# A change to a kernel

A Trainium2 kernel in raw Bass. Each change is traced through the code before it is run; then its result is given, and at the end why.

## The inputs

From the reference program:

~~~python
D_MODEL = 1024
BATCH = 1
SEQ = 256
DEPTH = 1
D_MIX = D_MODEL
HEAD_DIM = 64
D_ATTN = D_MIX // 2
N_Q_HEADS = D_ATTN // HEAD_DIM
N_KV_HEADS = 2
Q_PER_KV = N_Q_HEADS // N_KV_HEADS
WINDOW = 128
BLOCK = WINDOW
D_SSM = D_MIX - D_ATTN
SSM_GROUP = 16
N_SSM_GROUPS = D_SSM // SSM_GROUP
STATE = 64
D_KV = N_KV_HEADS * HEAD_DIM
D_IN = D_ATTN + 2 * D_KV + D_SSM
D_FF = ((8 * D_MODEL // 3 + 127) // 128) * 128
N_MOD = 9
EPS = 1e-6
DEPTH_2 = 2
RMS_EPS = 1e-6
D_FF_2 = 2816
MACARON_WEIGHT = 0.5
N_EVEN = (DEPTH_2 + 1) // 2
N_ODD = DEPTH_2 // 2
POOL_WIDTH = D_MODEL // 2
POOL_GROUPS = 4
POOL_GROUP_DIM = POOL_WIDTH // POOL_GROUPS
POOL_WINDOWS = (2, 4, 8, 16)
HYENA_WIDTH = D_MODEL // 2
HYENA_ORDER = 2
HYENA_SHORT_CONV = 3
HYENA_POS_DIM = 33
HYENA_FILTER_HIDDEN = 64
HYENA_FAST_DECAY_PCT = 0.3
HYENA_SLOW_DECAY_PCT = 1.5
HYENA_DECAY_TARGET = 1e-2
EVEN_IN_WIDTH = POOL_WIDTH + (HYENA_ORDER + 1) * HYENA_WIDTH
EVEN_OUT_WIDTH = POOL_WIDTH + HYENA_WIDTH
def setup_inputs(seed=0):
    out = dict(first_inputs(seed))
    for name, value in second_inputs(seed + 1).items():
        if name != "x":
            out[name + "_2"] = value
    return out
def setup_inputs(seed=0):
    import zlib
    import numpy as np
    out = dict(_drawn_inputs(seed))
    spreads = {}
    factors = {'g_pre_ff1': 3.622,
     'g_post_ff1': 4.798,
     'ssm_a_re': 8.0,
     'ssm_log_step': 2.886,
     'ssm_b_re': 3.159,
     'ssm_b_im': 3.277,
     'ssm_c_re': 3.066,
     'ssm_c_im': 3.217,
     'ssm_b_glu': 8.0,
     'g_attn_out': 2.694,
     'g_ssm_out': 3.086,
     'g_pre_ff2': 3.872,
     'g_post_ff2': 5.959,
     'pool_scale_2': 3.084,
     'mla_q_norm_g_2': 8.0,
     'mla_kv_norm_g_2': 8.0}
    for name, (base, spread) in spreads.items():
        noise = np.random.default_rng([zlib.crc32(name.encode()), seed]).standard_normal(out[name].shape)
        drawn = base * np.exp(spread * noise) if base else spread * noise
        out[name] = __import__('jax').numpy.asarray(drawn.astype(out[name].dtype))
    for name, factor in factors.items():
        out[name] = (out[name] * factor).astype(out[name].dtype)
    return out
~~~

## The kernel

This version passes the check below. Parts that the changes do not touch are left out, as marked.

~~~python
import math
from contextlib import ExitStack
import numpy as np
import concourse.bass as bass
from concourse import mybir
F32 = mybir.dt.float32
F32R = mybir.dt.float32r
I32 = mybir.dt.int32
ALU = mybir.AluOpType
ACT = mybir.ActivationFunctionType
AX = mybir.AxisListType
P = 128
D = 1024
KT = D // P
SEQ = 256
# ... lines 16 to 38 left out
FIRST = {}
# ... lines 40 to 45 left out
for _name, _n in (("c", 8), ("b_ada", 72), ("g_pre", 24), ("norm_g", 48), ("pool_scale", 4),
                  ("conv_b", 12), ("conv_w", 36), ("bias", 8), ("g_attn", 4), ("g_ssm", 4),
# ... lines 48 to 59 left out
def build_program(nc, panels, ada, cols, rows, sinks, ssm_mats, skip, tables, pool_mats, rope, near,
                  pool_w, decay, mlp_w, feats, x_in, out, spectrum, last_stage):
    ctx = ExitStack()
    with ctx:
# ... lines 64 to 67 left out
        X = sb("X", [P, MT, D])
# ... lines 69 to 71 left out
        h_hi = sb("h_hi", [P, KT, SEQ], F32R)
        h_lo = sb("h_lo", [P, KT, SEQ], F32R)
# ... lines 74 to 94 left out
        h32 = region(2048, KT, SEQ)
# ... lines 96 to 116 left out
        def col(name, i=0, n=1):
            at, _ = COLS[name]
            return C[:, at + i:at + i + n]
        bank = [ctx.enter_context(nc.psum_tensor(f"bank{i}", [P, 512], F32)) for i in range(8)]
# ... lines 121 to 139 left out
        def split_hi(act, g0, i=0):
# ... lines 141 to 144 left out
            act.activation(w_hi[:, slot, :], raw[:, slot, :], ACT.Copy).then_inc(hi_ready, 1)
        def split_lo(dve, g0, i=0):
            slot = g0 % RING
            dve.wait_ge(hi_ready, g0 + 1 + RING * i)
            dve.tensor_tensor(w_lo[:, slot, :], raw[:, slot, :], w_hi[:, slot, :].bitcast(F32),
                              ALU.subtract).then_inc(lo_ready, 1)
        def act_panels(act, first, n):
            for g in range(first, min(first + n, TOTAL)):
                split_hi(act, g)
        def dve_panels(dve, first, n):
            for g in range(first, min(first + n, TOTAL)):
                split_lo(dve, g)
# ... lines 157 to 162 left out
        def channel_product(pe, out_ap, g0, i=0, k_tiles=KT, at=0, k0=0, used=True, norm=None):
# ... lines 164 to 166 left out
            for k in range(k_tiles):
                w = slice(at + k * P, at + (k + 1) * P)
                if norm is not None:
                    pe.wait_ge(h_lo_done, KT * norm + k + 1)
                mm = product3(pe, out_ap, w_hi[:, slot, w], w_lo[:, slot, w], h_hi[:, k0 + k, :],
                              h_lo[:, k0 + k, :], k == 0, k == k_tiles - 1)
# ... lines 173 to 175 left out
        def token_quarter(pe, g0, q, xh, xl, start, stop):
            slot, m, w = g0 % RING, q // 2, quarter(q)
            t = slice(m * P, (m + 1) * P)
# ... lines 179 to 199 left out
        def last_quarter(pe, at):
            kind, n = STAGES[at]
            x = (f_hi[:, 1, :], f_lo[:, 1, :]) if kind == "ffn" else (h_hi[:, 7, :], h_lo[:, 7, :])
# ... lines 203 to 212 left out
        SS, RS, RSS, RRS = 0, 4, 6, 10
# ... lines 214 to 232 left out
        def mean_square(act, q, source, at):
            return act.activation(squares[:, q, :], source, ACT.Square, scale=D ** -0.5,
                                  accum_out=stat[:, at + q:at + q + 1])
        def quarter(q):
            return slice((q % 2) * 512, (q % 2) * 512 + 512)
# ... lines 238 to 250 left out
        def norm_act_rest(act, n):
            sc, sh = norm_scalars(n)
            for k in range(KT):
                act.wait_ge(turned, of_channel(n, k))
                if sh is not None and k in BY_ACT:
                    act.activation(h32[:, k, :], turned_out(n, k), ACT.Identity, scale=sc[:, k:k + 1],
                                   bias=sh[:, k:k + 1])
                act.activation(h_hi[:, k, :], turned_out(n, k), ACT.Identity, scale=sc[:, k:k + 1],
# ... lines 259 to 273 left out
        def row_act(act, n):
            act.wait_ge(row_product, rows_before(n) + 1)
            act.activation(rstd_row[:, :], row_bank(n)[:, 0:SEQ], ACT.Copy).then_inc(row_done, 1)
# ... lines 277 to 295 left out
        def low_dve(dve, n, order, lo=0, hi=KT):
            sc, sh = norm_scalars(n)
            for k in range(lo, hi):
                dve.wait_ge(h_hi_done, of_channel(n, k))
                ps = turned_out(n, k)
                hi_part = h_hi[:, k, :].bitcast(F32)
                if sh is None:
                    ins = dve.scalar_tensor_tensor(out=h_lo[:, k, :], in0=ps, scalar=sc[:, k:k + 1],
                                                   in1=hi_part, op0=ALU.mult, op1=ALU.subtract)
                else:
                    if k not in BY_ACT:
                        order(dve.tensor_scalar(h32[:, k, :], ps, sc[:, k:k + 1], sh[:, k:k + 1],
                                                ALU.mult, ALU.add))
                    ins = dve.tensor_tensor(h_lo[:, k, :], h32[:, k, :], hi_part, ALU.subtract)
# ... lines 310 to 312 left out
        def turn_pe(pe, n, k, m):
            tr = pe.transpose(turned_out(n, k)[:, m * P:(m + 1) * P], X[:, m, k * P:(k + 1) * P], ident[:, :])
            if m == MT - 1:
                tr.then_inc(turned, 1)
        def keep_busy(pe, to, times):
            for _ in range(times):
                pe.matmul(bank[to][:, 0:P], ones[:, :], ones[:, :], start=True, stop=True)
        def norm_turn_pe(pe, n):
            if n:
                keep_busy(pe, 7, 24)
# ... lines 323 to 329 left out
        def norm_pe(pe, n, first):
# ... lines 331 to 350 left out
            for k in range(KT):
                pe.wait_ge(h_lo_done, KT * n + k + 1)
                first(k)
                if n == 1 and k < KT - 1:
                    keep_busy(pe, 3, 1)
# ... lines 356 to 371 left out
        def ffn_pe(pe, n):
# ... lines 373 to 379 left out
            def first_up(k):
# ... lines 381 to 384 left out
                w = slice(k * P, (k + 1) * P)
                for g, out in ((base, gate_out(at, 0)), (base + 1, up_out(at, 0))):
                    mm = product3(pe, out, w_hi[:, g % RING, w], w_lo[:, g % RING, w], h_hi[:, k, :],
                                  h_lo[:, k, :], k == 0, k == KT - 1)
# ... lines 389 to 432 left out
        def ffn_act(act, n, order):
            base, s0, at = FIRST[("ffn", n)], FT * n, STAGES.index(("ffn", n))
            def hidden(f, i=0):
# ... lines 436 to 443 left out
                act.activation(f_hi[:, f % 2, :], ffn_buf[:, 2 + f % 2, :],
                               ACT.Copy).then_inc(f_hi_done, 1)
# ... lines 446 to 451 left out
            act_panels(act, base + 3, 2)
# ... lines 453 to 457 left out
            act_panels(act, base + 5, 3)
# ... lines 459 to 474 left out
            elif n == 1:
                for f in range(2, FT - 2):
                    act_panels(act, base + 3 * f + 2, 3)
# ... lines 478 to 482 left out
            for f in (FT - 2, FT - 1):
                act_panels(act, base + 3 * f + 2, 3)
                hidden(f)
            act_panels(act, base + 3 * FT + 2, 1)
        def ffn_dve(dve, n, order):
            base, s0, at = FIRST[("ffn", n)], FT * n, STAGES.index(("ffn", n))
            def hidden(f, i=0, between=None):
# ... lines 490 to 506 left out
                dve.tensor_tensor(f_lo[:, f % 2, :], ffn_buf[:, 2 + f % 2, :],
                                  f_hi[:, f % 2, :].bitcast(F32), ALU.subtract).then_inc(f_lo_done, 1)
            def tiles(lo, hi, middle=False):
                with dve.Fori(lo, hi) as i:
                    for f in (2, 3):
                        for j in range(3):
                            split_lo(dve, base + 3 * f + 2 + j, i)
# ... lines 514 to 669 left out
        def ada_first_dve(dve, order):
            dve.wait_ge(column_sums, 2)
            for j in range(2):
                order(dve.tensor_tensor(mods[:, j, :], bank[3][:, 8 * j:8 * j + 8],
                                        col("b_ada", 8 * j, 8), ALU.add))
            dve.scalar_tensor_tensor(out=pre_scale[:, 0, :], in0=mods[:, 1, :], scalar=1.0,
                                     in1=col("g_pre", 0, 8), op0=ALU.add,
# ... lines 677 to 697 left out
        def ada_middle_dve(dve, order):
            dve.wait_ge(column_sums, 6)
            for j in range(4):
                order(dve.tensor_tensor(mods[:, 2 + j, :], bank[6][:, 8 * j:8 * j + 8],
                                        col("b_ada", 8 * ADA_MIDDLE[1 + j], 8), ALU.add))
            order(dve.scalar_tensor_tensor(out=pre_scale[:, 1, :], in0=mods[:, 3, :], scalar=1.0,
                                           in1=col("g_pre", 8, 8), op0=ALU.add, op1=ALU.mult))
            dve.scalar_tensor_tensor(out=pre_scale[:, 2, :], in0=mods[:, 5, :], scalar=1.0,
                                     in1=col("g_pre", 16, 8), op0=ALU.add,
# ... lines 707 to 759 left out
        def params_exp_dve(dve, order):
            order(dve.tensor_copy(pr(T0), col("log_step", 0, 16)))
            round_off(dve, order, pr(T0), pr(T1), 1.0 / math.log(2.0), LN2_HI, LN2_LO)
            order(dve.tensor_scalar(pr(T2), pr(T0), 1.0 / 40320, None, ALU.mult))
        def params_angle_dve(dve, order):
# ... lines 765 to 771 left out
            order(dve.tensor_tensor(pr(XR), pr(DT), col("a_re", 0, 16), ALU.mult))
            order(dve.tensor_tensor(pr(YI), pr(DT), col("a_im", 0, 16), ALU.mult))
# ... lines 774 to 776 left out
        def params_rest_dve(dve, order):
# ... lines 778 to 790 left out
            are, aim = col("a_re", 0, 16), col("a_im", 0, 16)
# ... lines 792 to 801 left out
            order(dve.tensor_tensor(pr(T0), pr(T0), pr(T1), ALU.subtract))
            dve.tensor_tensor(pr(CI), pr(T0), pr(INV), ALU.mult).then_inc(params_done, 1)
        def params_act(act):
            act.wait_ge(angles_ready, 1)
            act.activation(pr(SIN), pr(YI), ACT.Sin).then_inc(angles_done, 1)
            act.activation(pr(SINH), pr(YI), ACT.Sin, scale=0.5).then_inc(angles_done, 1)
        def params_rest_act(act):
            act.activation(pr(TANH), pr(XR), ACT.Tanh, scale=0.5).then_inc(angles_done, 1)
# ... lines 810 to 813 left out
        def times_complex(pool, order, out_r, out_i, in_r, in_i, re, im):
# ... lines 815 to 818 left out
            order(pool.tensor_tensor(out_r, ta, tb, ALU.subtract))
# ... lines 820 to 823 left out
        def tables_pool(pool, order):
# ... lines 825 to 845 left out
            def double_angle(new_c, new_s):
# ... lines 847 to 849 left out
                pool.tensor_tensor(new_c, pr(T0), pr(T1), ALU.subtract)
# ... lines 851 to 860 left out
            while w < BLOCKS:
                tmp = rot_tmp[:, :, 0:w]
                new = slice(w, 2 * w)
# ... lines 864 to 866 left out
                order(pool.tensor_tensor(rc[:, :, new], rc[:, :, new], tmp, ALU.subtract))
# ... lines 868 to 875 left out
        def widen_act(act, to, source, j):
            for part in range(2):
                for g in range(2):
                    out = to[:, part, :, :].rearrange("p s (j g c) -> p s j g c", g=2, c=16)[:, :, :, g, :]
                    name = "minus_mask_n" if part and j else "mask_n"
                    act.activation(out, source[part].rearrange("p s (j c) -> p s j c", c=16), ACT.Copy,
                                   scale=col(name, g)).then_inc(map_evacuated, 1)
# ... lines 883 to 895 left out
        def near_map_act(act):
            act.wait_ge(map_in_psum, 1)
            for j in range(STEP):
                for i in range(j, STEP):
                    lag = slice(32 * (3 - i + j), 32 * (3 - i + j) + 32)
                    ins = act.activation(near_map[32 * j:32 * j + 32, :, 32 * i:32 * i + 32],
                                         bank[6][lag, :].rearrange("p (s c) -> p s c", c=32), ACT.Copy)
            ins.then_inc(map_evacuated, 1)
        def input_map_pe(pe, part):
            for r in range(4):
                n = 4 * part + r
                pe.wait_ge(map_evacuated, NEAR_MAP + max(n - 1, 0))
                for s in range(4 * r, 4 * r + 4):
                    tr = pe.transpose(bank[6 + n % 2][:, (s % 4) * P:(s % 4 + 1) * P], input_map[:, part, s, :],
                                      ident[:, :])
                tr.then_inc(map_in_psum, 1)
        def input_map_act(act, part):
            for r in range(4):
                n = 4 * part + r
                act.wait_ge(map_in_psum, n + 2)
                act.activation(input_map[:, part, 4 * r:4 * r + 4, :].rearrange("p s n -> p (s n)"),
                               bank[6 + n % 2][:, :], ACT.Copy).then_inc(map_evacuated, 1)
# ... lines 918 to 1005 left out
        def layer_dve(dve, order, layer):
            dve.wait_ge(mlp_product, layer + 1)
            order(dve.tensor_scalar(mlp_h, bank[7][0:64, 0:SEQ], col("mlp_b", layer)[0:64, :],
                                    col("sin_freq", layer)[0:64, :], ALU.add, ALU.mult))
# ... lines 1010 to 1025 left out
        def odd_dve(dve, o):
# ... lines 1027 to 1029 left out
            for m in range(MT):
                dve.tensor_tensor(eo[:, 2 * m + 1, :], taps[:, 2 * m, :], taps[:, 2 * m + 1, :],
                                  ALU.subtract).then_inc(even_odd, 1)
# ... lines 1033 to 1054 left out
        def decay_factors_act(act, o):
            if o:
                act.wait_ge(taps_done, 4)
            for m in range(MT):
                at = COLS["neg_t"][0] + m
                act.activation(decays[:, m, :], decay_rows, ACT.Exp, scale=C[:, at:at + 1]).then_inc(decay_done, 1)
# ... lines 1061 to 1072 left out
        def spectrum_rows_act(act, o, f):
            if o:
                act.wait_ge(spectrum_stored, 16)
            for s in range(2):
                q = 2 * f + s
                act.wait_ge(spec_product, 4 * o + q + 1)
                act.activation(spec[:, q, :], bank[6 + s][:, :], ACT.Copy).then_inc(spec_done, 1)
# ... lines 1080 to 1124 left out
        p_turned = region(10752, 2, 384)
# ... lines 1126 to 1148 left out
        p_in_psum = sem("p_in_psum")
        p_evac = sem("p_evac")
        pv_done = sem("pv_done")
# ... lines 1152 to 1155 left out
        attn_turned = sem("attn_turned")
        m_evac = sem("m_evac")
        m_hi = sem("m_hi")
        m_lo = sem("m_lo")
        u_stepped = sem("u_stepped")
        bu_done = sem("bu_done")
        bu_read = sem("bu_read")
# ... lines 1163 to 1177 left out
        M1 = FIRST[("mix1", 0)]
# ... lines 1179 to 1192 left out
        def m1_projection_pe(pe, j):
            if j >= 2:
                pe.wait_ge(m1_evac, j - 1)
            channel_product(pe, up_bank(j)[:, 0:SEQ], M1 + j)
        def attention_pe(pe, i):
            head = BY_QUERY[i]
            kv, j = head // 4, head % 4
            r = slice(64 * kv, 64 * kv + 64)
# ... lines 1201 to 1207 left out
        def attention_values_pe(pe, i):
            head = BY_QUERY[i]
            pe.wait_ge(sc_exp, 2 * i + 2)
            b = bank[4 + i % 2]
            if i >= 2:
                pe.wait_ge(p_evac, i - 1)
            for c in range(3):
                tr = pe.transpose(b[:, c * P:(c + 1) * P], scores[:, head, c * P:(c + 1) * P], ident[:, :])
            tr.then_inc(p_in_psum, 1)
        def attention_out_pe(pe, i):
            head = BY_QUERY[i]
            kv = head // 4
            pe.wait_ge(p_evac, i + 1)
            if i == 0:
                pe.wait_ge(sc_biased, 8)
            v = slice(64 * kv, 64 * kv + 64)
            o = slice(64 * head, 64 * head + 64)
            p = p_turned[:, i % 2, :]
            pe.matmul(bank[0][:, o], p[:, 0:P], v_tok[:, 0, v], start=True, stop=True)
            pe.matmul(bank[1][:, o], p[:, P:2 * P], v_tok[:, 0, v], start=True, stop=False)
            pe.matmul(bank[1][:, o], p[:, 2 * P:3 * P], v_tok[:, 1, v], start=False,
                      stop=True).then_inc(pv_done, 1)
        def input_pe(pe, b):
            pe.wait_ge(u_stepped, 4 * b + 4)
            if b >= 2:
                pe.wait_ge(bu_read, b - 1)
# ... lines 1234 to 1240 left out
        def output_pe(pe, b):
            pe.wait_ge(turned_done, 2 * b + 2)
            for q in range(4):
                s, at = 4 * b + q, (b % 2) * SEQ + q * BLOCKS
                to = bank[6 + b // 2]
                pe.matmul(to[:, at:at + BLOCKS], near_map[:, s, :], u_steps[:, s, :], start=True, stop=False)
                for part in range(2):
                    z = turned_states[b % 2][:, part, q * BLOCKS:(q + 1) * BLOCKS - 1]
                    mm = pe.matmul(to[:, at + 1:at + BLOCKS], output_map[:, part, s, :], z, start=False,
                                   stop=part == 1)
            mm.then_inc(y_done, 1)
        def mix1_pe(pe):
            def first_channels(k):
                if k == 0:
                    pe.wait_ge(lo_ready, M1 + 1)
                w = slice(k * P, (k + 1) * P)
                mm = product3(pe, up_bank(0)[:, 0:SEQ], w_hi[:, M1 % RING, w], w_lo[:, M1 % RING, w],
                              h_hi[:, k, :], h_lo[:, k, :], k == 0, k == KT - 1)
# ... lines 1259 to 1267 left out
            m1_projection_pe(pe, 6)
            input_pe(pe, 1)
            attention_pe(pe, 2)
            attention_pe(pe, 3)
            m1_projection_pe(pe, 7)
            m1_projection_pe(pe, 8)
            input_pe(pe, 2)
            output_pe(pe, 0)
            attention_pe(pe, 4)
            attention_pe(pe, 5)
            pe.wait_ge(m1_evac, 8)
            for m in range(MT):
                tr = pe.transpose(bank[7][:, m * P:(m + 1) * P], v_t[:, m * P:(m + 1) * P], ident[:, :])
            tr.then_inc(v_turned, 1)
            m1_projection_pe(pe, 9)
            input_pe(pe, 3)
            output_pe(pe, 1)
            attention_pe(pe, 6)
# ... lines 1286 to 1321 stand in the diff
            for k in range(4):
                for m in range(MT):
                    tr = pe.transpose(bank[4 + k // 2][:, (k % 2) * SEQ + m * P:(k % 2) * SEQ + m * P + P],
                                      attn[:, m, k * P:(k + 1) * P], ident[:, :])
                if k % 2:
                    tr.then_inc(attn_turned, 1)
        def of_step(b, j):
            return u_t[32 * b:32 * b + 32, :, :].rearrange("p q (j t) -> p q j t", j=STEP)[:, :, j, :]
        def by_query(row, half, wide=2):
            return row.rearrange("p (k j b) -> p k j b", k=2, b=wide)[:, :, 2 * half:2 * half + 2, :]
        def mix1_act(act, order):
            def project(j):
                split_hi(act, M1 + 3 + j)
                act.wait_ge(panel_used, M1 + j + 1)
                src = up_bank(j)[:, 0:SEQ]
                if j < 4:
                    ins = act.activation(u_t[:, j, :].rearrange("p (j t) -> p t j", j=STEP),
                                         src.rearrange("p (t j) -> p t j", j=STEP), ACT.Copy)
                elif j in (4, 7):
                    ins = act.activation(k_t if j == 4 else v_t, src, ACT.Copy)
                else:
                    ins = act.activation(q_t[:, (5, 6, 8, 9).index(j), :], src, ACT.Copy, scale=HD ** -0.5)
                ins.then_inc(m1_evac, 1)
            def step(b):
                for j in range(STEP):
                    act.activation(u_steps[32 * j:32 * j + 32, 4 * b:4 * b + 4, :], of_step(b, j),
                                   ACT.Copy).then_inc(u_stepped, 1)
            def exps(half):
                act.wait_ge(sc_max, 3 * half + 3)
                sink = by_query(m1_small[:, SINK, :], half)
                order(act.activation(sink, sink, ACT.Exp))
                for n in range(4):
                    head = BY_QUERY[4 * half + n]
                    for b, c in ((0, slice(0, P)), (1, slice(P, 3 * P))):
                        i = 2 * head + b
                        act.activation(scores[:, head, c], scores[:, head, c], ACT.Exp,
                                       bias=m1_small[:, NEGMAX, i:i + 1],
# ... lines 1359 to 1366 stand in the diff
                src = bank[6 + b // 2][:, (b % 2) * SEQ:(b % 2 + 1) * SEQ].rearrange("p (q t) -> p q t", q=4)
                for i in range(STEP):
                    act.activation(
                        y32[32 * b:32 * b + 32, :, :].rearrange("p q (i t) -> p q i t", i=STEP)[:, :, i, :],
                        src[32 * i:32 * i + 32, :, :], ACT.Gelu_apprx_tanh).then_inc(gelu_done, 1)
            for j in range(4):
                project(j)
            act.wait_ge(u_stepped, 4)
            step(1)
            project(4)
            step(2)
            project(5)
            step(3)
            for j in (6, 7, 8):
                project(j)
            act.wait_ge(v_turned, 1)
            act.activation(v_tok[:, :, :].rearrange("p m c -> p (m c)"), bank[7][:, 0:SEQ],
# ... lines 1384 to 1394 stand in the diff
            for b in range(2):
                act.activation(h_hi[:, 4 + 2 * b:6 + 2 * b, :], y32[:, 2 * b:2 * b + 2, :],
                               ACT.Copy).then_inc(y_hi, 1)
            act_panels(act, M1 + 13, 3)
            for m in range(MT):
                act.wait_ge(attn_done, m + 1)
                act.activation(region(17408 + 512 * m, 512), attn[:, m, :], ACT.Square,
                               accum_out=stat[:, 32 + m:33 + m]).then_inc(attn_squares, 1)
            for n in range(4):
                act.wait_ge(panel_used, M1 + 11 + n // 2)
                act.activation(gate_in[:, n, :], bank[6 + n // 2][:, (n % 2) * SEQ:(n % 2 + 1) * SEQ],
# ... lines 1406 to 1424 stand in the diff
        def rot_of(part, b):
            return rot[:, part, 4 * b:4 * b + 4, :].rearrange("p q t -> p (q t)").unsqueeze(1).to_broadcast(
                [P, 2, SEQ])
        def mix1_pool(pool, order):
            pool.wait_ge(ada_used, ADA_GATE_2)
            load_gain(pool, 1)
            pool.dma_start(sink_row, sinks.partition_broadcast(P)).then_inc(near_loaded, 16)
            pool.dma_start(near_sb, near).then_inc(near_loaded, 16)
            pool.wait_ge(h_lo_done, 2 * KT)
            order(pool.tensor_copy(decay_table, wide(pr(INV), BLOCKS)))
            pool.memset(decay_table[:, :, 0:1], 0.0).then_inc(rot_ready, 1)
            for b in range(4):
                pool.wait_ge(states_done, 2 * b + 2)
                if b >= 2:
                    pool.wait_ge(y_done, b - 1)
                z, t = states[b % 2], turned_states[b % 2]
                for part in range(2):
                    pool.tensor_tensor(rot_out[:, 2 * part:2 * part + 2, :], z, rot_of(part, b),
                                       ALU.mult).then_inc(rot_done, 1)
                pool.wait_ge(rot_done, 2 * b + 2)
                pool.tensor_tensor(t[:, 0, :], rot_out[:, 0, :], rot_out[:, 3, :],
                                   ALU.subtract).then_inc(turned_done, 1)
# ... lines 1447 to 1456 left out
        def states_dve(dve, order, s):
# ... lines 1458 to 1464 left out
            for part, dst in ((0, a), (1, x)):
                ins = dve.tensor_tensor(dst, w, rot_of(part, s), ALU.mult)
                if part:
                    then(dve, ins, bu_read, s + 1)
                else:
                    order(ins)
            order(dve.tensor_tensor(a[:, 0, :], a[:, 0, :], x[:, 1, :], ALU.add))
            order(dve.tensor_tensor(a[:, 1, :], a[:, 1, :], x[:, 0, :], ALU.subtract))
            r = decay_table[:, 4 * s:4 * s + 4, :].rearrange("p q t -> p (q t)")
            for part in range(2):
                dve.tensor_tensor_scan(x[:, part, :], r, a[:, part, :], 0.0, ALU.mult,
                                       ALU.add).then_inc(states_done, 1)
        def mix1_dve(dve, order):
            def bias(i):
                head = BY_QUERY[i]
                dve.wait_ge(sc_product, i + 1)
                then(dve, dve.scalar_tensor_tensor(out=scores[:, head, :], in0=near_sb,
                                                   scalar=2.0 ** -(head + 1),
                                                   in1=bank[i % 2][:, 0:384], op0=ALU.mult,
                                                   op1=ALU.add), sc_biased, i + 1)
# ... lines 1485 to 1490 stand in the diff
                mx, sx = by_query(m1_small[:, NEGMAX, :], half), by_query(m1_small[:, SINK, :], half)
                order(dve.tensor_tensor(most[1], most[1], most[2], ALU.max))
                for b in range(2):
                    order(dve.tensor_tensor(mx[:, :, :, b], most[b], sink, ALU.max))
                for b in range(2):
                    dve.tensor_tensor(sx[:, :, :, b], sink, mx[:, :, :, b], ALU.subtract).then_inc(sc_max, 1)
                dve.wait_ge(sc_max, 3 * half + 2)
                dve.tensor_scalar(mx, mx, -1.0, None, ALU.mult).then_inc(sc_max, 1)
            def attention_out():
                dve.wait_ge(sc_exp, 16)
                order(dve.tensor_tensor(m1_small[:, RDEN, :], m1_small[:, SUMS, :], m1_small[:, SINK, :],
                                        ALU.add))
                order(dve.reciprocal(m1_small[:, RDEN, :], m1_small[:, RDEN, :]))
                dve.wait_ge(pv_done, 8)
                rd = m1_small[:, RDEN, :].rearrange("p (h b) -> p h b", b=2)
                for b in range(2):
                    r = rd[:, :, b].unsqueeze(2).to_broadcast([P, 8, HD])
                    dve.tensor_tensor(attn[:, b, :].rearrange("p (h d) -> p h d", d=HD),
                                      bank[b][:, :].rearrange("p (h d) -> p h d", d=HD), r,
                                      ALU.mult).then_inc(attn_done, 1)
            for j in range(4):
                split_lo(dve, M1 + 3 + j)
            dve.wait_ge(m1_evac, 4)
            for j in range(STEP):
                dve.tensor_copy(u_steps[32 * j:32 * j + 32, 0:4, :], of_step(0, j)).then_inc(u_stepped, 1)
            split_lo(dve, M1 + 7)
            dve.wait_ge(rot_ready, 2)
            dve.wait_ge(near_loaded, 32)
            for s in range(4):
                states_dve(dve, order, s)
                if s == 2:
                    maxima(0)
                bias(2 * s)
                bias(2 * s + 1)
# ... lines 1525 to 1555 stand in the diff
            dve.tensor_scalar(rms_col[:, 0:MT], bank[4][:, 0:MT], 1.0 / 512, EPS, ALU.mult,
                              ALU.add).then_inc(rms_mean, 1)
            diagonals_dve(dve, MT, (rms_pow, 1), rms_diag_done)
            dve.wait_ge(rms_rows, 1)
            for n in range(4):
                dve.scalar_tensor_tensor(out=h32[:, 4 + n, :], in0=gated_y[:, n, :],
                                         scalar=col("g_ssm", n), in1=bank[4][:, 0:SEQ], op0=ALU.mult,
# ... lines 1563 to 1569 stand in the diff
            dve_panels(dve, M1 + 20, 3)
        forward = region(4096, 2, MT, SEQ)
        inverse = region(5120, 2, MT, SEQ)
        averages = region(6144, 4 * MT, SEQ)
        pool_ws = region(8192, 4, P)
        filters = region(8704, 8, 512)
        a_tok = region(12800, MT, 512)
        averaged = region(13824, 4, SEQ)
        conv = region(14848, 12, SEQ)
        z_tok = region(17920, MT, 512)
        product = region(18944, 4, 512)
        terms = region(20992, 4, 512)
        z_bias = region(23040, 4, SEQ)
        z_sum = region(24064, 2, SEQ)
        part = region(768, 2, SEQ)
        part_scaled = sem("part_scaled")
        m2_loaded = sem("m2_loaded")
        a_evac = sem("a_evac")
# ... lines 1588 to 1634 left out
        def turn_z_pe(pe, o):
            for c in range(4):
                pe.wait_ge(*((z_done, c + 1) if o else (conv_done, c + 1)))
                for m in range(MT):
                    tr = pe.transpose(bank[2 + m][:, c * P:(c + 1) * P],
                                      conv[:, c, m * P:(m + 1) * P], ident[:, :])
                    if c == 3:
                        tr.then_inc(z_turned, 1)
        def mix2_pe(pe):
            def first_tokens(k):
                g, w = M2 + k // 2, slice(512 * (k % 2), 512 * (k % 2) + 512)
                pe.wait_ge(lo_ready, g + 1)
                for m in range(MT):
                    t = slice(m * P, (m + 1) * P)
                    mm = product3(pe, bank[m][:, :], w_hi[:, g % RING, w], w_lo[:, g % RING, w],
                                  h_hi[:, k, t], h_lo[:, k, t], k == 0, k == KT - 1, weights_move=True)
# ... lines 1651 to 1684 left out
            for k in range(6):
# ... lines 1686 to 1688 left out
                token_product(pe, M2 + 16 + k, h_hi[:, k, :], h_lo[:, k, :], k == 0, False)
            pe.wait_ge(m2_lo, 5)
            last_two_products(pe, M2 + 22, (h_hi[:, 6, :], h_lo[:, 6, :]), (h_hi[:, 7, :], h_lo[:, 7, :]),
                              (m2_lo, 6), by_quarter(4))
        def mix2_act(act, order):
            def centre(j):
                act.wait_ge(part_scaled, j + 1)
                tile = (j + 8) % 12
                act.activation(conv[:, j, :], part[:, j % 2, :], ACT.Identity,
                               scale=col("conv_w", 12 + tile),
                               bias=col("conv_b", tile)).then_inc(conv_centre, 1)
            def evac_z(n):
                for m in range(MT):
                    act.wait_ge(z_turned, n + m + 1)
                    act.activation(z_tok[:, m, :], bank[2 + m][:, :], ACT.Copy).then_inc(z_evac, 1)
            def high(lo, hi):
                r = slice(lo, hi)
                act.activation(h_hi[:, r, :], h32[:, r, :], ACT.Copy).then_inc(m2_hi, 1)
            def bias(o):
                for c in range(4):
                    act.wait_ge(*((z_done, c + 1) if o else (conv_done, c + 1)))
                    act.activation(z_bias[:, c, :], conv[:, c, :], ACT.Copy,
                                   scale=col("bias", 4 * o + c)).then_inc(z_biased, 1)
            act_panels(act, M2 + 3, 4)
            row_act(act, 4)
            act.wait_ge(panel_used, M2 + 4)
            for m in range(MT):
                act.wait_ge(rstd_done, 2 * 4 + m + 1)
                act.activation(a_tok[:, m, :], bank[m][:, :], ACT.Copy,
                               scale=stat[:, RS + m:RS + m + 1]).then_inc(a_evac, 1)
            for j in range(12):
                split_hi(act, M2 + 7 + j)
                centre(j)
                if j == 4:
                    for b in range(2):
                        act.wait_ge(averages_done, b + 1)
                        act.activation(averaged[:, 2 * b:2 * b + 2, :].rearrange("p g t -> p (g t)"),
                                       bank[6 + b][:, :], ACT.Copy).then_inc(averages_evac, 1)
# ... lines 1727 to 1730 left out
                if j == 9:
                    for g in range(4):
                        act.wait_ge(grouped_done, g // 2 + 1)
                        act.activation(h32[:, g, :], bank[6 + g // 2][:, (g % 2) * SEQ:(g % 2 + 1) * SEQ],
                                       ACT.Copy, scale=col("pool_scale", g)).then_inc(m2_evac, 1)
            act_panels(act, M2 + 19, 3)
# ... lines 1737 to 1741 left out
            act_panels(act, M2 + 22, 4)
# ... lines 1743 to 1745 left out
            act_panels(act, M2 + 26, 1)
        def mix2_dve(dve, order):
# ... lines 1748 to 1751 left out
            def taps_of(j):
# ... lines 1753 to 1755 left out
                order(dve.scalar_tensor_tensor(out=dst[:, 1:SEQ], in0=src[:, 0:SEQ - 1],
                                               scalar=col("conv_w", tile), in1=dst[:, 1:SEQ],
                                               op0=ALU.mult, op1=ALU.add))
                then(dve, dve.scalar_tensor_tensor(out=dst[:, 0:SEQ - 1], in0=src[:, 1:SEQ],
                                                   scalar=col("conv_w", 24 + tile),
                                                   in1=dst[:, 0:SEQ - 1], op0=ALU.mult, op1=ALU.add),
                     conv_done, j + 1)
            def multiply(o, first_bank, f):
# ... lines 1764 to 1768 left out
                dve.tensor_tensor(product[:, 2 * f, :], terms[:, 0, :], terms[:, 3, :],
                                  ALU.subtract).then_inc(spectra_product, 1)
                then(dve, dve.tensor_tensor(product[:, 2 * f + 1, :], terms[:, 1, :], terms[:, 2, :],
                                            ALU.add), spectra_product, 4 * o + 2 * f + 2)
            def gate(o, c):
# ... lines 1774 to 1778 left out
                then(dve, dve.tensor_tensor(h32[:, 4 + c, :] if o else conv[:, c, :],
                                            z_sum[:, c % 2, :], conv[:, 4 + 4 * o + c, :],
                                            ALU.mult), z_done, 4 * o + c + 1)
            def low(n, lo, hi):
                dve.wait_ge(m2_hi, n)
                r = slice(lo, hi)
                dve.tensor_tensor(h_lo[:, r, :], h32[:, r, :], h_hi[:, r, :].bitcast(F32),
                                  ALU.subtract).then_inc(m2_lo, 1)
            dve_panels(dve, M2 + 3, 4)
            dve.wait_ge(row_done, rows_before(4) + 1)
            for j in range(8):
                scale_part(j)
                split_lo(dve, M2 + 7 + j)
                taps_of(j)
            dve.wait_ge(m2_loaded, 16 * 5)
            for f in range(2):
                multiply(0, 0, f)
                for j in (8 + 2 * f, 9 + 2 * f):
                    scale_part(j)
                    split_lo(dve, M2 + 7 + j)
# ... lines 1799 to 1859 left out
        def add_turned(eng, j):
            rows = slice(32 * j, 32 * j + 32)
# ... lines 1862 to 1868 left out
        def mix3_pe(pe):
            def first_latents(k):
                if k == 0:
                    pe.wait_ge(lo_ready, M3 + 2)
                w = slice(k * P, (k + 1) * P)
                for j in range(2):
                    g = M3 + j
                    mm = product3(pe, bank[j][:, 0:SEQ], w_hi[:, g % RING, w], w_lo[:, g % RING, w],
                                  h_hi[:, k, :], h_lo[:, k, :], k == 0, k == KT - 1)
# ... lines 1878 to 1883 left out
            for j in range(4):
                t = slice((j % 2) * P, (j % 2 + 1) * P)
# ... lines 1886 to 1904 left out
            token_product(pe, M3 + 9, h_hi[:, 2, :], h_lo[:, 2, :], True, True, result=False)
# ... lines 1906 to 1913 left out
            def turn(h):
# ... lines 1915 to 1917 left out
                for m in range(MT):
                    for c in range(MT):
                        tr = pe.transpose(bank[6 + h % 2][:, SEQ * c + P * m:SEQ * c + P * m + P],
                                          probs[:, h % 2, SEQ * m + P * c:SEQ * m + P * c + P], ident[:, :])
                tr.then_inc(probs_turned, 1)
# ... lines 1923 to 1944 left out
            for b in range(4):
                pe.wait_ge(divided, 2 + b // 2 * 2)
                for j in range(2):
                    for m in range(MT):
                        tr = pe.transpose(bank[4 + b][:, j * SEQ + m * P:j * SEQ + (m + 1) * P],
                                          attended[:, m, (2 * b + j) * P:(2 * b + j + 1) * P], ident[:, :])
                tr.then_inc(attended_turned, 1)
            pe.wait_ge(divided, 4)
            for k in range(6):
                pe.wait_ge(m3_lo, k // 2 + 1)
                token_product(pe, M3 + 10 + k, h_hi[:, k, :], h_lo[:, k, :], k == 0, False)
            last_two_products(pe, M3 + 16, (h_hi[:, 6, :], h_lo[:, 6, :]), (h_hi[:, 7, :], h_lo[:, 7, :]),
# ... lines 1957 to 1961 left out
        def mix3_act(act, order):
            act_panels(act, M3 + 3, 3)
# ... lines 1964 to 1968 left out
            for n in range(3):
                act.activation(latent_g[:, n, :], bank[n // 2][:, SEQ * (n % 2):SEQ * (n % 2) + SEQ],
                               ACT.Copy, scale=col("q_g", n) if n < 2 else col("kv_g")).then_inc(
# ... lines 1972 to 1974 left out
            act.activation(h_hi[:, 0:3, :], latent[:, :, :], ACT.Copy).then_inc(latent_hi, 1)
            act_panels(act, M3 + 6, 4)
            for b in range(4):
                act.wait_ge(panel_used, M3 + 5 + b // 2)
                order(act.activation(by_head(q_rows, b, 0), of_bank(b, 0), ACT.Copy))
                act.activation(by_head(q_rows, b, 1), of_bank(b, 1), ACT.Copy).then_inc(q_evac, 1)
            act_panels(act, M3 + 10, 3)
            act.wait_ge(panel_used, M3 + 9)
            for b in range(4):
                for odd in range(2):
                    ins = act.activation(by_head(k_rows, b, odd), of_bank(b, odd), ACT.Copy)
# ... lines 1986 to 1990 left out
            for half in range(2):
                act.activation(values[:, 0, 512 * half:512 * half + 512], bank[half][:, :],
                               ACT.Copy).then_inc(kv_act, 1)
            for h in range(MLA_HEADS):
# ... lines 1995 to 1997 left out
                for m in range(MT):
                    i = 2 * h + m
                    act.activation(probs[:, h % 2, SEQ * m:SEQ * m + SEQ],
                                   bank[4 + h % 2][:, SEQ * m:SEQ * m + SEQ], ACT.Exp, scale=SCALE,
# ... lines 2002 to 2005 left out
            for b in range(4):
                act.wait_ge(attended_turned, b + 1)
                act.activation(h_hi[:, 2 * b:2 * b + 2, :].rearrange("p k t -> p (k t)"),
                               bank[4 + b][:, :], ACT.Copy).then_inc(m3_hi, 1)
            act_panels(act, M3 + 16, 5)
        def mix3_dve(dve, order):
# ... lines 2012 to 2026 left out
            for tiles, rows in ((slice(0, 2), bank[3][:, 0:SEQ]), (slice(2, 3), bank[3][:, SEQ:2 * SEQ])):
# ... lines 2028 to 2031 left out
            dve.tensor_tensor(h_lo[:, 0:3, :], latent[:, :, :], h_hi[:, 0:3, :].bitcast(F32),
                              ALU.subtract).then_inc(latent_lo, 1)
            dve_panels(dve, M3 + 6, 1)
            dve.wait_ge(rope_loaded, 16)
            r, s = slice(64, 96), slice(96, 128)
# ... lines 2037 to 2063 left out
            for h in range(MLA_HEADS):
# ... lines 2065 to 2074 left out
                if h in (2, 5, 8, 11):
                    split_lo(dve, M3 + 12 + h // 3)
# ... lines 2077 to 2088 left out
            for b in range(4):
                dve.wait_ge(m3_hi, b + 1)
                r = slice(2 * b, 2 * b + 2)
                dve.tensor_tensor(h_lo[:, r, :].rearrange("p k t -> p (k t)"), bank[4 + b][:, :],
                                  h_hi[:, r, :].bitcast(F32).rearrange("p k t -> p (k t)"),
                                  ALU.subtract).then_inc(m3_lo, 1)
# ... lines 2095 to 2173 left out
        def _(act):
            order = Order(act, act_order)
            act.wait_ge(small_loaded, 16)
            act.activation(c_act, col("c", 0, 8), ACT.Silu).then_inc(c_ready, 1)
            norm_act_squares(act, 0)
            act_panels(act, 0, 3)
# ... lines 2180 to 2282 left out
def small_columns(a):
# ... lines 2284 to 2291 left out
    parts = [("c", cut(a["c"])), ("b_ada", cut(a["b_ada"])),
# ... lines 2293 to 2295 left out
             ("bias", cut(a["hyena_bias_2"])), ("g_attn", cut(a["g_attn_out"])),
# ... lines 2297 to 2374 left out
~~~

## The check

Each version is built for the chip and then run in the instruction-level simulator with its race detector on. The run must end, and the outputs must be finite and agree with the reference within bounds. A version can fail by a data race, a semaphore race, a deadlock, NaN or inf, wrong values, a read of memory that it has not written, or a refusal by the build. The simulator fills memory that was never written with NaN and refuses most reads of bytes that still belong to an earlier tile.

## Change 1, to the kernel above

~~~diff
--- before.py
+++ after.py
@@ -1286,36 +1286,42 @@
             attention_pe(pe, 7)
             pe.wait_ge(m1_evac, 10)
             pe.wait_ge(v_ready, 1)
-            for i in range(8):
-                attention_values_pe(pe, i)
-                if i:
-                    attention_out_pe(pe, i - 1)
-                if i == 1:
-                    output_pe(pe, 2)
-                if i == 4:
-                    output_pe(pe, 3)
-            attention_out_pe(pe, 7)
+            attention_values_pe(pe, 0)
+            attention_values_pe(pe, 1)
+            output_pe(pe, 2)
+            attention_out_pe(pe, 0)
+            attention_out_pe(pe, 1)
+            attention_values_pe(pe, 2)
+            attention_values_pe(pe, 3)
+            output_pe(pe, 3)
+            pe.wait_ge(bu_read, 4)
+            for i in range(2, 8):
+                keep_busy(pe, 3, 1)
+                attention_out_pe(pe, i)
+                if i < 6:
+                    attention_values_pe(pe, i + 2)
+            keep_busy(pe, 3, 4)
             pe.wait_ge(y_lo, 4)
             for n in range(4):
                 channel_product(pe, bank[6 + n // 2][:, (n % 2) * SEQ:(n % 2 + 1) * SEQ],
                                 M1 + 10 + n // 2, k_tiles=4, at=(n % 2) * 512, k0=4, used=n % 2 == 1)
             turn_attention_pe(pe)
             def out_product(k):
-                pe.wait_ge(m_lo, k // 2 + 1)
+                pe.wait_ge(m_lo, k + 1 if k < 4 else 3 + k // 2)
                 token_product(pe, M1 + 12 + k, h_hi[:, k, :], h_lo[:, k, :], k == 0, k == KT - 1)
-            out_product(0)
             pe.wait_ge(sig_done, 4)
             gate_pe(pe, 1, acc_gate_1, (6, 7))
-            out_product(1)
+            out_product(0)
             pe.wait_ge(gsq_done, 4)
+            pe.wait_ge(m_lo, 2)
             for m in range(MT):
                 for n in range(4):
                     mm = pe.matmul(bank[4][:, m:m + 1], y_squares[:, n, m * P:(m + 1) * P],
                                    ones[:, 0:1], start=n == 0, stop=n == 3)
             mm.then_inc(gsum_done, 1)
-            out_product(2)
+            out_product(1)
             rows_pe(pe, bank[4], MT, (rms_diag_done, 1), rms_rows)
-            for k in range(3, KT):
+            for k in range(2, KT):
                 out_product(k)
         def turn_attention_pe(pe):
             pe.wait_ge(attn_scaled, 2)
@@ -1359,8 +1365,6 @@
                                        accum_out=m1_small[:, SUMS, i:i + 1]).then_inc(sc_exp, 1)
             def probabilities(i):
                 act.wait_ge(p_in_psum, i + 1)
-                if i >= 2:
-                    act.wait_ge(pv_done, i - 1)
                 act.activation(p_turned[:, i % 2, :], bank[4 + i % 2][:, 0:384], ACT.Copy).then_inc(p_evac, 1)
             def gelu(b):
                 act.wait_ge(y_done, 2 * (b // 2) + 2)
@@ -1384,11 +1388,9 @@
                            ACT.Copy).then_inc(v_ready, 1)
             exps(0)
             project(9)
-            for i in range(4):
+            for i in range(2):
                 probabilities(i)
             exps(1)
-            for i in range(4, 8):
-                probabilities(i)
             for b in range(4):
                 gelu(b)
             act.wait_ge(gelu_done, 16)
@@ -1406,19 +1408,14 @@
                                ACT.Sigmoid, bias=col("b_glu", n)).then_inc(sig_done, 1)
             for k in range(4):
                 act.wait_ge(attn_turned, k // 2 + 1)
-                act.activation(h32[:, k, :], bank[4 + k // 2][:, (k % 2) * SEQ:(k % 2 + 1) * SEQ],
-                               ACT.Copy, scale=col("g_attn", k)).then_inc(m_evac, 1)
-            for b in range(2):
-                act.wait_ge(m_evac, 2 * b + 2)
-                act.activation(h_hi[:, 2 * b:2 * b + 2, :], h32[:, 2 * b:2 * b + 2, :],
-                               ACT.Copy).then_inc(m_hi, 1)
-            act_panels(act, M1 + 16, 2)
+                act.activation(h_hi[:, k, :], bank[4 + k // 2][:, (k % 2) * SEQ:(k % 2 + 1) * SEQ],
+                               ACT.Copy, scale=col("g_attn", k)).then_inc(m_hi, 1)
             for n in range(4):
                 act.wait_ge(gated, n + 1)
                 act.activation(y_squares[:, n, :], gated_y[:, n, :], ACT.Square).then_inc(gsq_done, 1)
-            act_panels(act, M1 + 18, 2)
+            act_panels(act, M1 + 16, 4)
             for b in range(2, 4):
-                act.wait_ge(m_evac, 2 * b + 2)
+                act.wait_ge(m_evac, 2 * b - 2)
                 act.activation(h_hi[:, 2 * b:2 * b + 2, :], h32[:, 2 * b:2 * b + 2, :],
                                ACT.Copy).then_inc(m_hi, 1)
             act_panels(act, M1 + 20, 3)
@@ -1485,6 +1482,11 @@
                 order(dve.tensor_reduce(max3[:, head, :],
                                         scores[:, head, :].rearrange("p (b k) -> p b k", b=3),
                                         AX.X, ALU.max))
+            def probabilities(i):
+                dve.wait_ge(p_in_psum, i + 1)
+                dve.wait_ge(p_evac, i)
+                dve.wait_ge(pv_done, i - 1)
+                dve.tensor_copy(p_turned[:, i % 2, :], bank[4 + i % 2][:, 0:384]).then_inc(p_evac, 1)
             def maxima(half):
                 most = [by_query(max3.rearrange("p h c -> p c h")[:, c, :], half, 1)[:, :, :, 0] for c in range(3)]
                 sink = by_query(sink_row, half, 1)[:, :, :, 0]
@@ -1525,31 +1527,43 @@
                 if s < 2:
                     split_lo(dve, M1 + 8 + s)
             maxima(1)
-            for j in range(10, 13):
-                split_lo(dve, M1 + j)
-            attention_out()
+            split_lo(dve, M1 + 10)
+            split_lo(dve, M1 + 11)
+            for i in range(2, 8):
+                probabilities(i)
+                if i == 3:
+                    split_lo(dve, M1 + 12)
             for b in range(2):
                 for j in range(2):
                     dve.wait_ge(y_hi, b + 1)
                     k = 4 + 2 * b + j
                     dve.tensor_tensor(h_lo[:, k, :], y32[:, 2 * b + j, :], h_hi[:, k, :].bitcast(F32),
                                       ALU.subtract).then_inc(y_lo, 1)
+            attention_out()
             for j in range(3):
                 split_lo(dve, M1 + 13 + j)
             for m in range(MT):
                 dve.wait_ge(attn_rstd, m + 1)
                 dve.tensor_scalar(attn[:, m, :], attn[:, m, :], stat[:, 32 + m:33 + m], None,
                                   ALU.mult).then_inc(attn_scaled, 1)
-            for n in range(4):
+            def gated_output(n):
                 dve.wait_ge(sig_done, n + 1)
                 dve.tensor_tensor(gated_y[:, n, :].rearrange("p (t i) -> p i t", i=STEP),
                                   gate_in[:, n, :].rearrange("p (i t) -> p i t", i=STEP),
                                   y32[:, n, :].rearrange("p (i t) -> p i t", i=STEP), ALU.mult).then_inc(gated, 1)
-            for b in range(2):
-                dve.wait_ge(m_hi, b + 1)
-                r = slice(2 * b, 2 * b + 2)
-                dve.tensor_tensor(h_lo[:, r, :], h32[:, r, :], h_hi[:, r, :].bitcast(F32),
-                                  ALU.subtract).then_inc(m_lo, 1)
+            def attention_low(k):
+                dve.wait_ge(m_hi, k + 1)
+                dve.scalar_tensor_tensor(out=h_lo[:, k, :],
+                                         in0=bank[4 + k // 2][:, (k % 2) * SEQ:(k % 2 + 1) * SEQ],
+                                         scalar=col("g_attn", k), in1=h_hi[:, k, :].bitcast(F32), op0=ALU.mult,
+                                         op1=ALU.subtract).then_inc(m_lo, 1)
+            gated_output(0)
+            gated_output(1)
+            attention_low(0)
+            gated_output(2)
+            gated_output(3)
+            for k in range(1, 4):
+                attention_low(k)
             dve_panels(dve, M1 + 16, 2)
             gate_dve(dve, 1, (6, 7), order)
             dve.wait_ge(gsum_done, 1)
@@ -1563,7 +1577,7 @@
                                          op1=ALU.mult).then_inc(m_evac, 1)
             dve_panels(dve, M1 + 18, 2)
             for b in range(2, 4):
-                dve.wait_ge(m_hi, b + 1)
+                dve.wait_ge(m_hi, b + 3)
                 r = slice(2 * b, 2 * b + 2)
                 dve.tensor_tensor(h_lo[:, r, :], h32[:, r, :], h_hi[:, r, :].bitcast(F32),
                                   ALU.subtract).then_inc(m_lo, 1)
~~~

### Trace

1. The hunks in order.
 - PE, attention tail: new order of `attention_values_pe`, `attention_out_pe` and `output_pe`, a wait `bu_read` 4, and `keep_busy` on bank 3. Banks 0, 1, 3, 4, 5, 7 are touched.
 - PE, out products: `m_lo` thresholds change; `out_product(0)`, `(1)`, `(2)` each move later; new wait `m_lo` 2 before the sums in bank 4.
 - ACT `probabilities`: the `pv_done` wait goes, and only i = 0, 1 remain on ACT.
 - ACT, attention half: `h_hi[:, k, :]` comes straight from banks 4/5 with `m_hi` per tile; panels M1+16..19 are merged after `y_squares`; `m_evac` threshold becomes 2b-2.
 - DVE: new `probabilities(i)` for i = 2..7; `attention_out` follows the `y_lo` work; `split_lo` M1+12 moves in after i = 3.
 - DVE: `gated_output` and `attention_low` replace the two loops, with `attention_low` reading banks 4/5.
 - DVE: `m_hi` threshold becomes b+3.

2. `p_evac` has two producers. Can a wait be met by the wrong increment? ACT makes 1 and 2. DVE at i = 2 runs `dve.wait_ge(p_evac, i)`, so its first increment follows both of ACT's. Later values are DVE's own. The order is total, so each wait has one meaning.

3. Does `p_turned` survive its readers? i = 0, 1 are first writes of slots 0, 1, so the dropped `pv_done` wait was never active there. DVE i = 2 (slot 0) waits `pv_done` 1, meaning out(0) is done; i = 3 waits 2; i = 7 waits 6, meaning out(5). Closed by `dve.wait_ge(pv_done, i - 1)`.

4. Banks 4/5 by hand. values(2) writes bank 4 after `p_evac` 1; values(3) bank 5 after 2; values(4) bank 4 after 3, which is DVE's i = 2; values(7) after 6, which is i = 5. No reader is left in the bank.

5. Can PE and DVE block each other?
 - PE: values 0, 1 need `sc_exp` 2, 4 from `exps(0)`. output(2) needs `turned_done` 6, which Pool gives after `states_done` 6 and `y_done` 1. out 0, 1 need `p_evac` 1, 2 from ACT. values 2, 3 need `sc_exp` 6, 8, still from `exps(0)`.
 - output(3) needs `turned_done` 8. Pool b = 3 waits `y_done` 2, given by output(1).
 - Trip i = 2: out(2) needs `p_evac` 3, hence DVE i = 2, hence `p_in_psum` 3 and `pv_done` 1, both issued already. values(4) needs `sc_exp` 10, from `exps(1)`, which needs `sc_max` 6. `maxima(1)` precedes the DVE copies.
 - Trip i = 5: out(5) needs `p_evac` 6; values(7) gives `p_in_psum` 8. Trips 6 and 7 issue out and no values. `pv_done` ends at 8 and `p_in_psum` at 8.
 - `split_lo` M1+12 needs `hi_ready` M1+13, which `project(9)` gives before ACT's copies. No cycle appears.

6. Bank 3 in `keep_busy`. Could `states_dve(3)` still be reading input results? The bank lines of `input_pe` are left out, but `pe.wait_ge(bu_read, 4)` follows the last consumption of all four. The projections ended at `m1_evac` 10. Later out products start with k == 0 on the same engine. The wait is reachable: `then(dve, ins, bu_read, s + 1)` at s = 3 needs nothing after this point of PE.

7. Gelu now starts earlier. Reads of bank 6 for b = 0, 1 wait `y_done` 2; bank 7 waits 4. output(2) and output(3) write bank 7 only, so no bank clash arises. Does `y32` share bytes with `scores`, whose later heads are still being transposed, or with `u_steps` or the maps read by output(3)? Formerly `p_in_psum` 8 ordered those. The placement of `y32` is left out, so this stays open and no failure can be rested on it.

8. y products: `h_lo[:, 4..7, :]` follow `y_hi`, given by ACT after gelu. PE waits `y_lo` 4 before writing banks 6/7, which lies after the gelu reads. ACT needs nothing from `attention_out` before giving `y_hi`, so its later place makes no cycle. `attention_out` waits `sc_exp` 16 and `pv_done` 8 before it reads banks 0/1.

9. Attention half, data. `attn_turned` counts 1 after bank 4 is full and 2 after bank 5, so ACT never reads a bank PE still writes here. `attention_low(k)` waits `m_hi` k+1. It has one PSUM input, one SBUF input and a `[P, 1]` scalar, legal under the Trainium skill's PSUM page (at most one PSUM tensor input). The value is g·ps minus the rounded part, as in `low_dve`.

10. Are ACT and DVE in the same bank at once? After `m_hi` 1, ACT may read columns 256:512 of bank 4 (k = 1) while `attention_low(0)` reads columns 0:256. The same holds for bank 5 with k = 3 and k = 2. The Trainium skill, on PSUM collisions, counts read against read on one bank and quadrant as an error on the chip. No write takes part and the bytes are disjoint, so it is no memory race in the ordinary sense. Whether the checker counts read pairs is not shown. `low_dve` also reads `turned_out(n, k)` after a wait on ACT's `h_hi_done`, but the bank mapping of `turned_out` is left out, so it does not settle the point.

11. Bank 4 reuse by the sums: `m_lo` 2 means DVE tiles 0 and 1 are read, and through `m_hi` 2 ACT's too. The sums then write bank 4, while DVE may still be in bank 5. Closed. `gate_pe` writes banks 6/7 after `sig_done` 4, the former readers' count, as before.

12. Counts. `m_lo`: four single increments plus two is 6. `out_product` waits 1, 2, 3, 4, 5, 5, 6, 6. `m_hi`: 4 + 2; DVE waits 5 and 6. `m_evac`: now only the four from DVE's ssm tiles; ACT waits 2 and 4. Each matches. Since `h32[:, 0..3, :]` is no longer written here, its shown readers were checked: both were replaced by bank reads.

13. Panels. DVE's `dve_panels(M1 + 16, 2)` needs ACT's splits, now after `gated` 4, which DVE gives first. Should slot reuse require PE to finish a panel, as with a ring of 4, M1+17 needs out(1). That follows gate_pe and the sums, which need `sig_done`, `gsq_done` and `m_lo` 2, all available. M1+18 and M1+19 would need out(2) and out(3), after `rows_pe`. That waits on DVE work placed before `dve_panels(M1 + 18, 2)`, and no printed ACT line after the merged panels feeds it. No cycle.

14. Weighing: no certain fault was met. The riskiest new access is DVE's copy into `p_turned` beside PE's reads, closed by `dve.wait_ge(pv_done, i - 1)`. What remains is possible only: read pairs in banks 4/5 counted as a conflict, or an unseen overlap of `y32`. The forecast is a pass, with a data race as the main alternative.

Verdict before the run: it passes the check (chance of passing: 71 in 100).

### Result

The version failed with a data race.

~~~text
PsumBankConflict: PSUM bank conflict (core 0): DVE READ(bank4) and the earlier Activation READ(bank4) both use PSUM bank 4, partitions 0-31, and nothing orders them: the earlier instruction is Activation instruction #263 and engine DVE is only synchronized with Activation instructions through #262.
Prior Instruction I-1313 : ACT Activation wait:S[attn_turned]>=1 out=[dt.float32r@h_hi_set+256:[[2048, 128], [1, 256]]] in=[dt.float32@bank4_set+256:[[512, 128], [1, 256]], 0, dt.float32@C_set+213:[[287, 128], [1, 1]], 0] func=ActivationFunctionType.Copy  update:S[m_hi]++1
Current Instruction I-3301 : DVE TensorScalarPtr wait:S[m_hi]>=1 out=[dt.float32r@h_lo_set:[[2048, 128], [1, 256]]] in=[dt.float32@bank4_set:[[512, 128], [1, 256]], dt.float32@C_set+212:[[287, 128], [1, 1]], dt.float32@h_hi_set:[[2048, 128], [1, 256]]] op0=AluOpType.mult reverse0=False op1=AluOpType.subtract reverse1=False apply_transpose=False is_tensor_scalar_addr=False is_scalar_tensor_tensor=True is_tensor_tensor_scan=False negate_second_output=False  update:S[m_lo]++1
~~~

## Trying a fix

Step 10 found this fault. DVE I-3301 is `attention_low(0)`, released by `m_hi` 1, while ACT I-1313, the k = 1 copy, still reads `bank4` at +256. Both tiles of a bank must be copied first; the same wait also exposes k = 2 in bank 5.

~~~diff
--- before.py
+++ after.py
@@ -1553,5 +1553,5 @@
                                   y32[:, n, :].rearrange("p (i t) -> p i t", i=STEP), ALU.mult).then_inc(gated, 1)
             def attention_low(k):
-                dve.wait_ge(m_hi, k + 1)
+                dve.wait_ge(m_hi, 2 * (k // 2) + 2)
                 dve.scalar_tensor_tensor(out=h_lo[:, k, :],
                                          in0=bank[4 + k // 2][:, (k % 2) * SEQ:(k % 2 + 1) * SEQ],
~~~

Tiles 0 and 1 now wait `m_hi` 2, tiles 2 and 3 wait 4, so ACT has left the bank before DVE enters it. ACT gives all four counts needing only `attn_turned`, whose `attn_scaled` 2 DVE supplies earlier, so no cycle arises. The later counts 5 and 6 stay. The remaining risk is a later fault in the reordered tail that this conflict hid. Chance of passing: 82 in 100.

The patched version passed the check.

The pass confirms that two tile copies per bank before DVE's read satisfy the checker; the patched version was not run on a chip. The patch cures the fault and gives up low-part work on a bank's first tile before its second is copied. "Both tiles of a bank must be copied first" is too strong: with DVE's waits left at `m_hi` k+1, ACT's odd copies k could wait on `m_lo` k instead (not run). "Still reads" says more than the message, which reports only that nothing orders the two reads.

## Why change 1 failed

The deciding rule is in the Trainium skill's PSUM page: two engines may not access one bank and 32-partition quadrant together, two reads of disjoint columns included. Before the change DVE took its operand from `h32` in SBUF, so ACT alone read the attention banks there. On a chip the same fault would be expected whenever the two reads overlap (not run).

The trace in hindsight. Step 10 found the exact pair and its twin in bank 5, then set them aside: "No write takes part and the bytes are disjoint", and "Whether the checker counts read pairs is not shown". Both sentences hold, but setting the pairs aside was the error, since the rule it cited was enough to reject the version, and the result reports this bank conflict as a data race.

Step 14 then called the pair "possible only". The missing order was certain from the code: ACT's loop has no wait on `m_lo`, and `m_hi` k+1 says nothing about the copy of tile k+1.

Step 9 tested legality and values of the new operand, which are sound.

The `y32` doubt of step 7 concerns an order that the patched version keeps, and no race was reported there.

To carry over. When a change makes a second engine read or write PSUM directly, list both engines' accesses by bank and 32-partition quadrant. Require an order for every pair from the two engines that shares a bank and a quadrant, two reads of disjoint columns included.
